# A change to a kernel

A Trainium2 kernel in raw Bass. Each change is traced through the code before it is run; then its result is given, and at the end why.

## The inputs

From the reference program:

~~~python
D_MODEL = 2048
BATCH = 1
SEQ = 256
DEPTH = 2
GRID_W = 64
CTX_LEN = 256
N_MIXERS = 2
EPS = 1e-6
GLA_HEADS = 4
GLA_KEY_DIM = D_MODEL // 2
GLA_VAL_DIM = D_MODEL
GLA_DK = GLA_KEY_DIM // GLA_HEADS
GLA_DV = GLA_VAL_DIM // GLA_HEADS
GLA_GATE_RANK = 16
GLA_GATE_NORM = 16.0
GLA_CHUNK = 64
GLA_IN_DIM = 2 * GLA_KEY_DIM + 2 * GLA_VAL_DIM
DIFF_HEAD_DIM = 128
DIFF_HEADS = D_MODEL // (2 * DIFF_HEAD_DIM)
DIFF_VAL_DIM = 2 * DIFF_HEAD_DIM
DIFF_WIDTH = DIFF_HEADS * DIFF_VAL_DIM
DIFF_IN_DIM = 4 * DIFF_WIDTH
Q_BLOCK = 128
ROPE_BASE = 10000.0
kernel_name = "hybrid_gla_diffattn_prefix_dit"
_drawn_inputs = setup_inputs
def setup_inputs(seed: int = 0) -> dict:
    key = jax.random.key(seed)
    ks = jax.random.split(key, 24)
    n_a = (DEPTH + N_MIXERS - 1) // N_MIXERS
    n_b = DEPTH // N_MIXERS
    nrm = jax.random.normal
    f32 = jnp.float32
    D = D_MODEL
    return {
        "x": nrm(ks[0], (BATCH, SEQ, D), f32),
        "c": nrm(ks[1], (BATCH, D), f32),
        "ctx": nrm(ks[2], (BATCH, CTX_LEN, D), f32),
        "c_ctx": nrm(ks[3], (D,), f32),
        "norm_w": 1.0 + 0.02 * nrm(ks[4], (DEPTH, D), f32),
        "ada_w": nrm(ks[5], (DEPTH, D, 3 * D), f32) * D ** -0.5,
        "ada_b": 0.02 * nrm(ks[6], (DEPTH, 3 * D), f32),
        "gla_w_in": nrm(ks[7], (n_a, D, GLA_IN_DIM), f32) * D ** -0.5,
        "gla_gate_a1": nrm(ks[8], (n_a, 2, D, GLA_GATE_RANK), f32) * D ** -0.5,
        "gla_gate_a2": nrm(ks[9], (n_a, 2, GLA_GATE_RANK, GLA_KEY_DIM), f32) * GLA_GATE_RANK ** -0.5,
        "gla_gate_b": 0.1 * nrm(ks[10], (n_a, 2, GLA_KEY_DIM), f32),
        "gla_gn_w": 1.0 + 0.02 * nrm(ks[11], (n_a, GLA_DV), f32),
        "gla_w_out": nrm(ks[12], (n_a, GLA_VAL_DIM, D), f32) * GLA_VAL_DIM ** -0.5,
        "diff_w_in": nrm(ks[13], (n_b, D, DIFF_IN_DIM), f32) * D ** -0.5,
        "diff_qn_w": 1.0 + 0.02 * nrm(ks[14], (n_b, 2, DIFF_HEAD_DIM), f32),
        "diff_kn_w": 1.0 + 0.02 * nrm(ks[15], (n_b, 2, DIFF_HEAD_DIM), f32),
        "diff_lam": 0.1 * nrm(ks[16], (n_b, 4, DIFF_HEAD_DIM), f32),
        "diff_subln_w": 1.0 + 0.02 * nrm(ks[17], (n_b, DIFF_VAL_DIM), f32),
        "diff_w_out": nrm(ks[18], (n_b, DIFF_WIDTH, D), f32) * DIFF_WIDTH ** -0.5,
    }
def setup_inputs(seed=0):
    import zlib
    import numpy as np
    out = dict(_drawn_inputs(seed))
    spreads = {}
    factors = {'norm_w': 3.164,
     'gla_gn_w': 5.721,
     'diff_qn_w': 8.0,
     'diff_kn_w': 8.0,
     'diff_subln_w': 8.0}
    for name, (base, spread) in spreads.items():
        noise = np.random.default_rng([zlib.crc32(name.encode()), seed]).standard_normal(out[name].shape)
        drawn = base * np.exp(spread * noise) if base else spread * noise
        out[name] = __import__('jax').numpy.asarray(drawn.astype(out[name].dtype))
    for name, factor in factors.items():
        out[name] = (out[name] * factor).astype(out[name].dtype)
    return out
~~~

## The kernel

This version passes the check below. Parts that the changes do not touch are left out, as marked.

~~~python
import math
from contextlib import ExitStack
import numpy as np
import concourse.bass as bass
from concourse import mybir
F32 = mybir.dt.float32
F32R = mybir.dt.float32r
I32 = mybir.dt.int32
ACT = mybir.ActivationFunctionType
ALU = mybir.AluOpType
AX = mybir.AxisListType
P = 128
D = 2048
NT = 4
TOK = NT * P
X0, X1, C0, C1 = range(NT)
NK = D // P
CW = 512
PAIRS = NK // 2
RING = 4
EPS = 1e-6
GRID_W = 64
ROPE_BASE = 10000.0
G_HEADS, G_DK, G_DV, G_RANK = 4, 256, 512, 16
G_NORM = 16.0
HALF = 64
A_HEADS, A_D, A_DV = 8, 128, 256
LAMBDA_INIT = 0.8 - 0.6 * math.exp(-0.3)
OUT0 = 3 * G_HEADS
DIFF = OUT0 + 4
OUT1 = DIFF + 2 * A_HEADS
CHUNKS = OUT1 + 4
QUADS = 32
HALF_COLS = D // 2
HALVES = 8
WEIGHS = HALVES * NK
GATE0, SHIFT1, SCALE1, GATE1 = range(4)
def weigh_places():
    at_ = []
# ... lines 40 to 57 stand in the diff
    for c, p, n in weigh_places():
        at_ = c * PAIRS + p
        for _ in range(n):
            m = len(table)
            if m < WEIGHS and not (m and m % NK == 0 and at_ < table[-1] + 2) and (m < 6 * NK or c > DIFF):
                table.append(at_)
    assert len(table) == WEIGHS and table[6 * NK - 1] <= (OUT0 + 3) * PAIRS + 6
    return table
WEIGH_AT = weigh_table()
SUM_AT = [WEIGH_AT[NK * i + NK - 1] - 2 for i in range(HALVES)]
SUM_OUT = [n + 4 for n in SUM_AT]
COLUMNS_AT = {SUM_AT[3] + 4: 5, SUM_AT[5] + 2: 6}
BY_ACT = range(2 * SHIFT1, 2 * GATE1)
def startup_slot(n):
    if n < 8:
        return n % 3, n // 3
    r, s = (n - 8) // 6, (n - 8) % 6
    return (3 + s, r) if s < 4 else (s - 4, 3 + r)
ACT_TILES = (9, 11, 13, 15)
def pieces(c):
    return 2 if c < OUT0 and c % 3 == 0 or DIFF <= c < OUT1 else 1
def landed(c, p):
    return 16 * (2 * sum(pieces(i) for i in range(c)) + pieces(c) * (p // RING + 1))
def out1_pair(s):
    if s < 14:
        return s // 7, s % 7
    if s < 16:
        return s - 14, 7
    return s // 8, s % 8
OUT1_DONE = (15, 16, 24, 32)
V_C, V_CCTX, V_NORM, V_GATEB, V_GN, V_LAM, V_SUB, V_ROWS = 0, 16, 32, 64, 80, 84, 88, 90
class Steps:
    def __init__(self, eng, sem):
        self.eng, self.sem, self.n = eng, sem, 0
    def step(self, ins):
        ins.then_inc(self.sem, 1)
        self.n += 1
    def wait(self):
        self.eng.wait_ge(self.sem, self.n)
def build(nc, io, out):
    with ExitStack() as ctx:
        def sb(name, shape, dt=F32):
            return ctx.enter_context(nc.sbuf_tensor(name, shape, dt))
        def sem(name):
            return ctx.enter_context(nc.semaphore(name))
# ... lines 103 to 127 left out
        stat = sb("stat", [P, 4, 8])
# ... lines 129 to 131 left out
        def view(at, *shape):
            n = int(np.prod(shape))
            v = work[:, at:at + n]
# ... lines 135 to 148 left out
        v_sb = view(2048, NT, CW)
# ... lines 150 to 161 left out
        o_sb = view(t0, NT, CW)
        o_sq = view(t0 + 2048, CW)
        at = view(t0 + 3072, 3, CW)
# ... lines 165 to 189 left out
        bank = [ctx.enter_context(nc.psum_tensor(f"bank{i}", [P, CW], F32)) for i in range(8)]
# ... lines 191 to 203 left out
        silu_ok = sem("silu_ok")
        row_ok = sem("row_ok")
        ada_used = sem("ada_used")
        mod_sum = sem("mod_sum")
        tile_in = [sem(f"tile_in{i}") for i in range(2)]
        weighed = sem("weighed")
        half_sum, half_out = sem("half_sum"), sem("half_out")
        gate_b_in = sem("gate_b_in")
        d2_ok = sem("d2_ok")
        ada_taken = sem("ada_taken")
        w_hi_ok = sem("w_hi_ok")
        w_split = sem("w_split")
        pair_done = sem("pair_done")
        acc_ok = sem("acc_ok")
        freed = [sem(f"freed{i}") for i in range(NT)]
        sq_ok = sem("sq_ok")
        mean_ok = sem("mean_ok")
        rs_ok = sem("rs_ok")
        xn_ok = sem("xn_ok")
        xt_ok = sem("xt_ok")
        xT_dve, xT_act = sem("xT_dve"), sem("xT_act")
        ident_in = sem("ident_in")
        rs_diag, rs_row_t, xr_ok = sem("rs_diag"), sem("rs_row_t"), sem("xr_ok")
        def moved(k):
            if k in ACT_TILES:
                return xT_act, ACT_TILES.index(k) + 1
            return xT_dve, k + 1 - sum(i < k for i in ACT_TILES)
        a1_t = sem("a1_t")
        hf_ok = sem("hf_ok")
        hi_ok = sem("hi_ok")
        acts_ok = sem("acts_ok")
        a1_hi_ok, a1_ok, z_ok, zT_ok = (sem(n) for n in ("a1_hi_ok", "a1_ok", "z_ok", "zT_ok"))
        logit_ok = sem("logit_ok")
        logit_out = sem("logit_out")
        ln_ok = sem("ln_ok")
        d_ok = sem("d_ok")
        e_ok = sem("e_ok")
        til_ok = sem("til_ok")
# ... lines 242 to 248 stand in the diff
        x1_ok = sem("x1_ok")
        k_ok = sem("k_ok")
        kt_t = sem("kt_t")
        kT_ok = sem("kT_ok")
        q_ok = sem("q_ok")
        qt_t = sem("qt_t")
        qT_ok = sem("qT_ok")
        s_ok = sem("s_ok")
        max_ok = sem("max_ok")
        p_ok = sem("p_ok")
        a_ok = sem("a_ok")
        at_t = sem("at_t")
        aT_ok = sem("aT_ok")
        pv_ok = sem("pv_ok")
        ut0_t, uT0_ok = sem("ut0_t"), sem("uT0_ok")
        ut_t = sem("ut_t")
        u1T_ok = sem("u1T_ok")
        lam_t, lam_pr_ok, lam_e, lam_ok = sem("lam_t"), sem("lam_pr_ok"), sem("lam_e"), sem("lam_ok")
        y_ok = sem("y_ok")
        y_out = [sem(f"y_out{i}") for i in range(2)]
        dve_step = sem("dve_step")
        act_step = sem("act_step")
        block = ctx.enter_context(nc.Block())
        CONSTS = 3 * 16 + 5
        @block.sync
        def _(sp):
            for dst, src in (
                (vec1[V_C:V_C + NK], io["c"].rearrange("o (k p) -> (o k) p", p=P)),
                (vec1[V_CCTX:V_CCTX + NK], io["c_ctx"].rearrange("(k p) -> k p", p=P)),
                (vec1[V_NORM:V_NORM + 2 * NK], io["norm_w"].rearrange("l (k p) -> (l k) p", p=P)),
            ):
                sp.dma_start(dst, src).then_inc(vec_in, 16)
            sp.dma_start(ident[:], io["ident"]).then_inc(ident_in, 16)
            sp.sem_inc(w_split, RING)
            sp.sem_inc(pair_done, RING)
            aw0 = io["ada_w"][0].rearrange("(k p) (s n) -> p k s n", p=P, n=D)
            def startup_quad(n):
# ... lines 286 to 315 left out
            def load_pair(c, p, parts):
                moves = parts(p)
                sp.wait_ge(w_split, c * PAIRS + (p + 1))
# ... lines 319 to 331 left out
            def load_chunk(c, parts, following):
                for p in range(PAIRS):
# ... lines 334 to 338 left out
                    for m in range(WEIGHS):
                        if c * PAIRS + p == (6 if m < 2 else WEIGH_AT[m - 2]):
# ... lines 341 to 363 left out
            def out0(j, following):
                load_chunk(j + OUT0, one_range(wo, j * CW), following)
            def k_and_v(h):
                return side_by_side(wd, h * A_DV + D, h * A_DV + 2 * D)
            def attention_head(h, following):
                c = h * 2 + DIFF
# ... lines 370 to 383 left out
            for h in range(1, G_HEADS - 1):
                gla_head(h, q_and_k(h + 1))
            gla_head(G_HEADS - 1, one_range(wo, 0))
# ... lines 387 to 393 left out
            def out1(i):
                def parts(p):
                    j, kp = out1_pair(i * PAIRS + p)
# ... lines 397 to 410 left out
        def _(act):
# ... lines 412 to 414 left out
            def split(c, p):
                act.wait_ge(raw_in[p % RING], landed(c, p))
                act.wait_ge(pair_done, c * PAIRS + (p + 1))
                act.activation(w_hi[:, p % RING], raw[:, p % RING], ACT.Copy).then_inc(w_hi_ok, 1)
                for i in BY_ACT:
                    if SUM_OUT[i] == c * PAIRS + p:
# ... lines 421 to 424 left out
            def rsqrt(n, width):
                act.wait_ge(mean_ok, n)
                st.step(act.activation(stat[:, 3, 0:width], stat[:, 1, 0:width], ACT.Ln))
                st.wait()
                act.activation(stat[:, 2, 0:width], stat[:, 3, 0:width], ACT.Exp, scale=-0.5).then_inc(rs_ok, 1)
            def row_squares():
                for t in range(NT):
                    act.wait_ge(x_in[t], 16)
                    act.activation(hi[:, 4 * t:4 * t + 4, :].rearrange("p k n -> p (k n)"), u[:, t, :], ACT.Square,
                                   accum_out=stat[:, 0, t:t + 1])\
# ... lines 435 to 458 left out
            def half_rows(i):
# ... lines 460 to 463 left out
                act.activation(ada_rows[rows], bank[7][rows], ACT.Copy).then_inc(half_out, 1)
# ... lines 465 to 499 left out
            def high_out0(p):
                for k in (2 * p, 2 * p + 1):
                    act.wait_ge(uT0_ok, k + 1)
                    act.wait_ge(pair_done, (OUT0 - 1) * PAIRS + (p + 1 + RING))
# ... lines 504 to 508 left out
            def gla_head(h, first):
# ... lines 510 to 513 left out
                if not first:
                    head_columns_out(h - 1)
                splits(c + 1, range(1, 4))
                for n in range(4):
                    act.wait_ge(logit_out, h * 4 + (n + 1))
                    st.step(act.activation(ln_t[:, n], bcum[:, n], ACT.Abs))
                    st.wait()
                    st.step(act.activation(ln_t[:, n], ln_t[:, n], ACT.Exp, scale=-1.0))
                    st.wait()
                    act.activation(ln_t[:, n], ln_t[:, n], ACT.Ln, bias=1.0).then_inc(ln_ok, 1)
                splits(c + 1, range(4, 6))
                decays(h, 0)
                splits(c + 1, range(6, 8))
                splits(c + 2, range(0, 2))
                decays(h, 1)
                splits(c + 2, range(2, 3))
                for t in range(NT):
                    if t == NT - 1:
                        act.wait_ge(pair_done, c * PAIRS + (2 * PAIRS + RING))
                    else:
                        act.wait_ge(acc_ok, h * 9 + (3 + t + 1))
                    act.activation(v_sb[:, t], bank[t][:], ACT.Copy).then_inc(freed[t], 1)
                splits(c + 2, range(3, 5))
                decays(h, 2)
                for p in range(5, 8):
                    split(c + 2, p)
                    if h == G_HEADS - 1:
                        high_out0(p - 5)
                decays(h, 3)
                for p in range(0, 4):
                    split(c + 3, p)
                    if h == G_HEADS - 1 and p < 3:
                        high_out0(p + 3)
                for t in range(NT):
                    if t == NT - 1:
                        act.wait_ge(pair_done, c * PAIRS + (3 * PAIRS + RING))
                    else:
                        act.wait_ge(acc_ok, c * 3 + (6 + t + 1))
# ... lines 552 to 561 stand in the diff
            for h in range(1, G_HEADS):
                gla_head(h, False)
            def load_residual():
                act.wait_ge(acts_ok, NK + 12)
                for t in range(NT):
                    src = io["x"][0] if t < C0 else io["ctx"][0]
                    act.dma_start(u[:, t, :], src[(t % 2) * P:(t % 2 + 1) * P, :]).then_inc(xres_in, 16)
            split(OUT0, 4)
            load_residual()
            split(OUT0, 5)
            high_last(0)
            high_last(1)
            split(OUT0, 6)
            high_last(2)
            high_last(3)
            split(OUT0, 7)
            def x1_columns_out(ks):
                for k in ks:
                    act.wait_ge(x1t_t, k + 1)
                    act.activation(x1T[:, k], x1_bank(k)[:], ACT.Copy).then_inc(x1T_ok, 1)
            def high1(k):
                act.wait_ge(x1s_ok, k + 1)
                for m in range(2):
                    x = slice(m * 2 * P, (m + 1) * 2 * P)
                    last = act.activation(hi[:, k, x], x1T[:, k, x], ACT.Identity, bias=mod[:, 2, k, m:m + 1])
                last.then_inc(hi_ok, 1)
            def slice_squares(j):
                for t in range(NT):
                    act.wait_ge(x1_ok, j * NT + t + 1)
                    if (j, t) != (0, 0):
                        act.wait_ge(sq_ok, NT + NT * G_HEADS + j * NT + t)
                    act.activation(x1_junk, u[:, t, j * CW:(j + 1) * CW], ACT.Square,
                                   accum_out=x1_sq[:, t, j:j + 1]).then_inc(sq_ok, 1)
            for j in range(1, 4):
                splits(j + OUT0, range(4))
                slice_squares(j - 1)
                splits(j + OUT0, range(4, 8))
                x1_columns_out(range(4 * j - 4, 4 * j))
            splits(DIFF, range(2))
            splits(DIFF, range(2, 4))
            slice_squares(3)
            rsqrt(G_HEADS + 2, NT)
            for k in range(NK):
# ... lines 605 to 609 left out
                if k >= 4 and k % 2 == 0 and k < 12:
                    split(DIFF, k // 2 + 2)
            def softmax(h, parts=range(4)):
                for i in parts:
                    act.wait_ge(max_ok, h * 4 + (i + 1))
                    act.activation(probs[:, i // 2, i % 2], bank[4 + i][:], ACT.Exp, bias=smx[:, 0, i:i + 1],
                                   scale=A_D ** -0.5, accum_out=smx[:, 1, i:i + 1]).then_inc(p_ok, 1)
            BATCH = G_HEADS + 2
            def high_out1(p):
                for k in (2 * p, 2 * p + 1):
                    if p < 7:
                        act.wait_ge(u1T_ok, p + 1)
                        act.wait_ge(pair_done, (OUT1 - 1) * PAIRS + (p + 1 + RING))
# ... lines 623 to 625 left out
            def attention_head(h, before):
                c = h * 2 + DIFF
# ... lines 628 to 643 left out
                for t in range(2):
                    act.wait_ge(freed[t], h * 2 + (DIFF + 2))
# ... lines 646 to 668 left out
            rsqrt(A_HEADS * 3 + BATCH, 2)
            high_out1(7)
            splits(OUT1 + 1, range(7, 8))
            def store(j):
                act.wait_ge(y_ok, j * 2 + 2)
                for t in range(2):
                    act.dma_start(out[0][t * P:(t + 1) * P, bass.ds(j * CW, CW)], yrow[:, 2 * (j % 2) + t]).then_inc(y_out[j % 2], 16)
            splits(OUT1 + 2, range(4))
            store(0)
            store(1)
            splits(OUT1 + 2, range(4, 8))
            splits(OUT1 + 3, range(4))
            store(2)
            splits(OUT1 + 3, range(4, 8))
            store(3)
            for i in range(2):
                act.wait_ge(y_out[i], 4 * 16)
        @block.tensor
        def _(pe):
            def startup_quads(first, last):
                for n in range(first, last):
                    slot, uses = startup_slot(n)
                    q, i = n // 8, n % 8
                    pe.wait_ge(ada_in[slot], 32 * (1 + uses))
                    if i == 0 and q == 1:
                        pe.wait_ge(lam_e, 1)
                    elif i == 0 and q >= 2:
                        pe.wait_ge(ada_taken, q - 1)
                    for j in range(4):
                        last = pe.matmul(bank[6 + q % 2][32 * j:32 * j + 32, :], silu_p[:, 2 * i + j // 2, :],
                                         quad_slot[slot][:, j, :], start=(i == 0), stop=(i == 7), skip_group_check=True)
                    last.then_inc(ada_used, 1)
            def startup_sum(q):
                pe.wait_ge(row_ok, q + 1)
                for n in range(4):
                    last = pe.matmul(bank[6 + q % 2][:, 4 * n:4 * n + 4], ada_rows[:, n * P:(n + 1) * P], sel[:, 0:4],
                                     start=(n == 0), stop=True, skip_group_check=True)
                last.then_inc(mod_sum, 1)
# ... lines 707 to 712 stand in the diff
                    pe.wait_ge(ada_taken, 5 if i < 6 else 6)
                for m in range(2 if i < 2 * GATE1 else 1):
                    for b in range(2):
                        row = 32 * (2 * (i % 2) + b)
                        last = pe.matmul(bank[7][row:row + 32, :], sel[:, 13 - m:45 - m],
                                         ada_acc[:, m, b * CW:(b + 1) * CW], start=(m == 0),
                                         stop=(m == 1 or i >= 2 * GATE1), skip_group_check=True)
# ... lines 720 to 725 stand in the diff
                last.then_inc(mod_sum, 1)
            def background(c, p):
                at_ = c * PAIRS + p
                for i in range(HALVES):
                    if SUM_AT[i] == at_:
                        half_sums(i)
                if at_ in COLUMNS_AT:
                    column_sum(COLUMNS_AT[at_])
            def gate_broadcast(b, j, cond):
                at_ = 4 + 2 * j + cond
                pe.matmul(b[:], sel[:, at_:at_ + 1].broadcast_to([P, P]), gate_sums[:], start=True, stop=True)\
                    .then_inc(gate_t, 1)
            def project_pair(c, p, tiles, rows_stationary, frees=None, acts=None, halves=range(2)):
                pe.wait_ge(w_split, c * PAIRS + (p + 1 + RING))
                for j in halves:
                    if acts is not None:
                        pe.wait_ge(acts_ok, acts + 2 * p + j + 1)
                    k, wh, wl = 2 * p + j, w_hi[:, p % RING, j], w_lo[:, p % RING, j]
                    for t in range(tiles):
                        if k == 0 and frees is not None:
                            pe.wait_ge(freed[t], frees(t))
                        x = slice(t * P, (t + 1) * P)
                        if rows_stationary:
                            ops = ((hi[:, k, x], wl), (hi[:, k, x], wh), (lo[:, k, x], wh))
                        else:
                            ops = ((wl[:, x], hi[:, k, :]), (wh[:, x], hi[:, k, :]), (wh[:, x], lo[:, k, :]))
                        for i, (a, b) in enumerate(ops):
                            last = pe.matmul(bank[t][:], a, b, start=(k == 0 and i == 0),
                                             stop=(k == NK - 1 and i == 2))
                        if k == NK - 1 and t < tiles - 1:
                            last.then_inc(acc_ok, 1)
                    if j == 1:
                        last.then_inc(pair_done, 1)
            def project(c, frees, rows_stationary, tiles=NT, acts=None, after=None):
                for p in range(PAIRS):
                    project_pair(c, p, tiles, rows_stationary, frees, acts)
                    if after is not None:
                        after(p)
# ... lines 764 to 812 left out
            pe.wait_ge(const_in, CONSTS)
            startup_quads(0, 1)
            row_transposes(8)
            startup_quads(1, 2)
            row_transposes(12)
            startup_quads(2, 3)
            lambda_sums()
            inverse_rms_row()
            startup_quads(3, 5)
            gate_weight_transposes()
            startup_quads(5, 9)
            startup_sum(0)
            for q in range(2):
                n = 8 * (q + 1)
                startup_quads(n + 1, n + 2)
                first_pair(2 * q)
                startup_quads(n + 2, n + 5)
                first_pair(2 * q + 1)
                gate_columns(q)
                startup_quads(n + 5, n + 9)
                startup_sum(q + 1)
            startup_quads(25, 26)
            first_pair(4)
            startup_quads(26, 29)
            first_pair(5, range(1))
            startup_quads(29, QUADS)
            gate_columns(2, range(8, 11))
            startup_sum(3)
            first_pair(5, range(1, 2))
            gate_columns(2, range(11, 12))
            first_pair(6)
            first_pair(7)
            gate_columns(3)
            def gate_logits(h):
                pe.wait_ge(a2_in, h * 64 + 64)
                pe.wait_ge(uT0_ok, 4 * h)
                for n in (0, 2, 1, 3):
                    rows = slice(2 * G_RANK, 4 * G_RANK) if n < 2 else slice(0, 2 * G_RANK)
# ... lines 851 to 857 stand in the diff
                return pe.matmul(out_, k_part, q_part, start=start, stop=True, skip_group_check=True)
            DIAG = {X0: (6, 0), X1: (6, 384), C0: (4, 256), C1: (5, 384)}
            def tok(v, t, n=P, at_=0):
                return v[:, t * P + at_:t * P + at_ + n]
            def unit_scores(h, n):
                pe.wait_ge(til_ok, h * 4 + (n + 1))
                if n == 0:
                    pe.wait_ge(half_out, sum(at_ < (3 * h + 1) * PAIRS + 5 for at_ in SUM_AT))
                back, first = n < 2, n == 0
                score(bank[4][:, 0:256], tok(kb, C0), qB if back else qA, first)
                score(bank[5][:, 0:256], tok(kb, C1), qA if back else qB, first)
                if back:
                    score(bank[6][:, 256:384], tok(kb, X1), tok(qh, X0), first)
                    score(bank[5][:, 256:384], tok(kb, C1), tok(qh, C0))
                else:
                    score(bank[6][:, 128:256], tok(kb, X0), tok(qh, X1))
                    score(bank[4][:, 384:512], tok(kb, C0), tok(qh, C1))
                for t in range(NT):
                    b, at_ = DIAG[t]
                    low, high = slice(0, HALF), slice(HALF, P)
                    if back:
                        score(bank[b][high, at_:at_ + HALF], k1[:, t], q1[:, t])
                        col = 256 + t * HALF
                        clears = first and t == 0
                        score(bank[7][low, col:col + HALF], tok(k2, t, HALF), tok(q2, t, HALF), clears)
                        last = score(bank[7][high, col:col + HALF], tok(k2, t, HALF, HALF), tok(q2, t, HALF, HALF),
                                     clears)
                    else:
                        score(bank[b][low, at_ + HALF:at_ + P], k1[:, t], q1[:, t])
                        score(bank[b][low, at_:at_ + HALF], tok(k2, t, HALF), tok(q2, t, HALF))
                        last = score(bank[b][high, at_ + HALF:at_ + P], tok(k2, t, HALF, HALF),
                                     tok(q2, t, HALF, HALF))
                last.then_inc(unit_done, 1)
            READ = {X0: ((C0, 0, 0), (C1, 1, 0), (X0, 2, 0), (X1, 2, 256)),
                    X1: ((C0, 0, 128), (C1, 1, 128), (X0, 2, 128), (X1, 2, 384)),
                    C0: ((C0, 0, 256), (C1, 1, 256)),
# ... lines 894 to 904 stand in the diff
                pe.wait_ge(u_ok, NT * (h + 1))
                for i in tiles:
                    if i == 3:
                        if h < G_HEADS - 1:
                            pe.wait_ge(uT0_ok, 4 * h + 1)
                        else:
                            pe.wait_ge(acts_ok, NK + 13)
                    for t in range(NT):
                        last = pe.transpose(bank[4 + i % 3][:, t * P:(t + 1) * P], o_sb[:, t, i * P:(i + 1) * P], ident[:])
                    last.then_inc(ut0_t, 1)
            def gla_head(h):
                c = h * 3
                if h > 0:
                    pe.wait_ge(d2_ok, h)
                    project(c, lambda t: c, False, after=lambda p: head_transposes(h - 1, {4: range(3), 5: range(3, 4)}[p]) if p in (4, 5) else None)
                gate_logits(h)
                project(c + 1, lambda t: c + 1, True,
                        after=lambda p: unit_scores(h, 0) if p == 5 else None)
                def after(p):
                    if p in (0, 3, 6):
                        unit_scores(h, {0: 1, 3: 2, 6: 3}[p])
                project(c + 2, lambda t: c + 2, True, after=after)
                head_outputs(h)
            for h in range(G_HEADS):
                gla_head(h)
            def block_gates(j):
                pe.wait_ge(half_out, 2)
                if j > 0:
                    pe.wait_ge(gate_ok, 2 * j)
                for cond in range(2):
# ... lines 935 to 941 stand in the diff
                    head_transposes(G_HEADS - 1, range(3))
                elif p == 4:
                    head_transposes(G_HEADS - 1, range(3, 4))
            project(OUT0, lambda t: OUT0, True, acts=NK, after=between_out0)
            def x1_transposes(ks):
                for k in ks:
                    pe.wait_ge(x1_ok, 4 * (k // 4) + 4)
                    if k % 4 == 3:
                        pe.wait_ge(x1T_ok, k - 2)
                    else:
                        pe.wait_ge(x1T_ok, k // 4 * 4)
                        pe.wait_ge(gate_ok, 2 * (k // 4) + 2)
                    if k == 14:
                        pe.wait_ge(ada_taken, 6)
                    for t in range(NT):
                        last = pe.transpose(x1_bank(k)[:, t * P:(t + 1) * P], u[:, t, k * P:(k + 1) * P], ident[:])
                    last.then_inc(x1t_t, 1)
            def later_out0(j):
                c = OUT0 + j
                def after(p):
                    if p == 3:
                        x1_transposes(range(4 * j - 4, 4 * j - 1))
                    elif p == 4:
                        x1_transposes((4 * j - 1,))
                    elif p == 6:
                        pe.wait_ge(x1T_ok, 4 * j - 1)
                        block_gates(j)
                project(c, lambda t: c, True, after=after)
            for j in range(1, 4):
                later_out0(j)
            x1_transposes((12, 13, 14))
            pe.wait_ge(rs1_diag, 1)
            pe.matmul(bank[6][:], ones[:], diag1.rearrange("p t i -> p (t i)"), start=True, stop=True).then_inc(rs1_row_t, 1)
            def frees(h, second):
                def of(t):
                    return h * 2 + (DIFF + second) if t < 2 else h + DIFF
                return of
            def key_transposes(h):
# ... lines 980 to 992 left out
            def attention_scores(h):
                pe.wait_ge(qT_ok, h + 1)
                pe.wait_ge(kT_ok, h * 2 + 2)
                pe.wait_ge(half_out, sum(at_ < (DIFF + 2 * h + 2) * PAIRS + 2 for at_ in SUM_AT))
# ... lines 997 to 1000 left out
            def weight_transposes(h):
                pe.wait_ge(a_ok, h * 2 + 2)
                for b in range(2):
                    for kt in (2 * b, 2 * b + 1):
                        for t in range(2):
                            at_ = (kt % 2) * 256 + t * P
                            last = pe.transpose(bank[4 + b][:, at_:at_ + P], probs[:, t, 0, kt * P:(kt + 1) * P], ident[:])
                    last.then_inc(at_t, 1)
            def attention_outputs(h):
                pe.wait_ge(aT_ok, h * 2 + 2)
                for t in range(2):
                    for kt in range(NT):
                        last = pe.matmul(bank[6][:, t * A_DV:(t + 1) * A_DV], aT[:, kt, t * P:(t + 1) * P],
                                         kv[:, kt, A_DV:CW], start=(kt == 0), stop=(kt == NT - 1))
                last.then_inc(pv_ok, 1)
            def output_transposes(h):
                pe.wait_ge(u_ok, NT * G_HEADS + 2 * h + 2)
# ... lines 1018 to 1022 left out
            def gate_rows(n):
                pe.wait_ge(half_out, HALVES)
# ... lines 1025 to 1027 left out
            def attention_head(h, behind):
                c = h * 2 + DIFF
# ... lines 1030 to 1044 left out
            def output_pair(s):
                j, kp = out1_pair(s)
                c, p = OUT1 + s // PAIRS, s % PAIRS
                pe.wait_ge(w_split, c * PAIRS + (p + 1 + RING))
                for e in range(2):
# ... lines 1050 to 1052 left out
                    for t in range(2):
                        b = 2 * (j % 2) + t
                        if k == 0:
                            pe.wait_ge(freed[b], (OUT1 if b < 2 else DIFF + A_HEADS) + j // 2)
# ... lines 1057 to 1064 left out
            for s in range(4 * PAIRS):
# ... lines 1066 to 1069 left out
        def _(dve):
            st = Steps(dve, dve_step)
            def complete(n, c, t, tiles=NT):
                if t == tiles - 1:
                    dve.wait_ge(pair_done, c * PAIRS + (PAIRS + RING))
                else:
                    dve.wait_ge(acc_ok, n + (t + 1))
            def low(c, p):
                dve.wait_ge(w_hi_ok, c * PAIRS + (p + 1))
                dve.tensor_tensor(w_lo[:, p % RING], raw[:, p % RING], w_hi[:, p % RING].bitcast(F32), ALU.subtract)\
                    .then_inc(w_split, 1)
                at_ = c * PAIRS + p
                for i in range(HALVES):
                    if SUM_OUT[i] == at_ and i not in BY_ACT:
                        add_half(i)
                for m in range(WEIGHS):
                    if WEIGH_AT[m] == at_:
# ... lines 1087 to 1103 left out
            def add_half(i):
# ... lines 1105 to 1107 left out
                dve.tensor_tensor(gate_sums[rows], gate_sums[rows], bank[7][rows], ALU.add).then_inc(half_out, 1)
# ... lines 1109 to 1111 left out
            def newton(width, done=None):
                v, r, s = (stat[:, i, 0:width] for i in (1, 2, 3))
# ... lines 1114 to 1126 left out
            def mean_squares(width, count):
                dve.tensor_scalar(stat[:, 1, 0:width], stat[:, 0, 0:width], 1.0 / count, EPS, ALU.mult, ALU.add)\
# ... lines 1129 to 1197 left out
            dve.tensor_tensor(ada_rows[:].rearrange("p (t i) -> p t i", t=NT), ident[:].unsqueeze(1).broadcast_to([P, NT, P]),
                              stat[:, 2, 0:NT].unsqueeze(2).broadcast_to([P, NT, P]), ALU.mult).then_inc(rs_diag, 1)
# ... lines 1200 to 1247 left out
            DIAG = {X0: (2, 0), X1: (2, 384), C0: (0, 256), C1: (1, 384)}
# ... lines 1249 to 1257 left out
            def gla_head(h, first):
# ... lines 1259 to 1271 left out
                else:
                    dve.wait_ge(u_ok, h * NT)
# ... lines 1274 to 1290 left out
                st.wait()
                unit_tildes(h, 0, (c + 1, range(4, 6)))
                lows(c + 1, range(6, 8))
                lows(c + 2, range(0, 2))
                unit_tildes(h, 1, (c + 2, ()))
                lows(c + 2, range(2, 4))
                unit_tildes(h, 2, (c + 2, range(4, 5)))
                d2 = bank[7][:, 256:512].rearrange("p (t s) -> p t s", s=HALF)
                for half in range(2):
                    r = slice(half * HALF, (half + 1) * HALF)
                    last = dve.copy_predicated(d2m[r, :, r], mask2[r].unsqueeze(1).broadcast_to([HALF, NT, HALF]), d2[r])
                last.then_inc(d2_ok, 1)
                if h < G_HEADS - 1:
                    lows(c + 2, range(5, 7))
                    unit_tildes(h, 3, (c + 2, range(7, 8)))
                    lows(c + 3, range(0, 3))
                else:
                    low(c + 2, 5)
                    low_out0(0)
                    low(c + 2, 6)
                    unit_tildes(h, 3, (c + 2, range(7, 8)))
                    low_out0(1)
                    low_out0(2)
                    for p in range(3):
                        low(c + 3, p)
                        low_out0(p + 3)
                dve.wait_ge(unit_done, h * 4 + 4)
                dve.tensor_copy(at[:, 0, 0:256], bank[4][:, 0:256])
                for t in range(NT):
                    b, col = DIAG[t]
                    last = dve.copy_predicated(d1m[:, t, :], mask1[:], bank[4 + b][:, col:col + P])
                st.step(last)
                dve.tensor_copy(at[:, 0, 384:512], bank[4][:, 384:512])
                dve.tensor_copy(at[:, 1, 0:384], bank[5][:, 0:384])
                dve.tensor_copy(at[:, 2, 128:384], bank[6][:, 128:384])
                st.wait()
                for t in range(NT):
                    b, col = DIAG[t]
# ... lines 1329 to 1341 stand in the diff
                gla_head(h, False)
            def gate_copy(n, cond):
                dve.wait_ge(gate_t, n + 1)
                dve.tensor_copy(gate_row[:, cond], bank[5 + n % 2][:]).then_inc(gate_ok, 1)
            for cond in range(2):
                gate_copy(cond, cond)
            lows(OUT0, range(4, 6))
            low_last(0)
            low_last(1)
            low(OUT0, 6)
            low_last(2)
            low_last(3)
            low(OUT0, 7)
            def after_layer0(j):
                c = j + OUT0
                if j > 0:
                    lows(c, range(4, 8))
                lows(c + 1, range(0, 3))
                if j == 1:
                    take_columns(5, 3)
                if j > 0:
                    for cond in range(2):
                        gate_copy(2 * j + cond, cond)
                if j == 3:
                    take_columns(6, 4)
                dve.wait_ge(gate_ok, 2 * j + 2)
                dve.wait_ge(xres_in, 64)
                for t in range(NT):
                    x1 = u[:, t, bass.ds(j * CW, CW)]
                    complete(j * 3 + 3 * OUT0, c, t)
                    dve.tensor_tensor(y_part[:, t % 2], bank[t][:], gate_row[:, t // 2], ALU.mult).then_inc(freed[t], 1)
                    dve.wait_ge(freed[t], c + 1)
                    dve.tensor_tensor(x1, y_part[:, t % 2], x1, ALU.add).then_inc(x1_ok, 1)
                if j < 3:
                    low(c + 1, 3)
            for j in range(4):
                after_layer0(j)
            scale_columns(1, 6)
            dve.wait_ge(sq_ok, NT + NT * G_HEADS + 4 * NT)
            st.step(dve.tensor_reduce(stat[:, 0, 0:NT], x1_sq[:], AX.X, ALU.add))
            st.wait()
            inverse_rms(G_HEADS + 2, NT, D)
            dve.tensor_tensor(diag1, ident[:].unsqueeze(1).broadcast_to([P, NT, P]),
                              stat[:, 2, 0:NT].unsqueeze(2).broadcast_to([P, NT, P]), ALU.mult).then_inc(rs1_diag, 1)
            def scaled1(k):
                dve.wait_ge(x1T_ok, k + 1)
                for m in range(2):
                    x = slice(m * 2 * P, (m + 1) * 2 * P)
                    last = dve.scalar_tensor_tensor(x1T[:, k, x], x1T[:, k, x], mod[:, 3, k, m:m + 1], bank[6][:, x],
                                                    ALU.mult, ALU.mult)
                last.then_inc(x1s_ok, 1)
            def remainder1(k):
                dve.wait_ge(hi_ok, 2 * NK + k + 1)
                for m in range(2):
                    x = slice(m * 2 * P, (m + 1) * 2 * P)
                    last = dve.scalar_tensor_tensor(lo[:, k, x], x1T[:, k, x], mod[:, 2, k, m:m + 1],
                                                    hi[:, k, x].bitcast(F32), ALU.add, ALU.subtract)
                last.then_inc(acts_ok, 1)
            low(DIFF, 3)
            dve.wait_ge(rs1_row_t, 1)
            for k in range(NK):
# ... lines 1403 to 1405 left out
                if k in (5, 7, 9, 11):
                    low(DIFF, (k + 3) // 2)
# ... lines 1408 to 1430 left out
            def squares(dst, src, groups):
                st.step(dve.tensor_tensor(dst, src, src, ALU.mult))
                st.wait()
                st.step(dve.tensor_reduce(stat[:, 0, 0:groups],
                                          flat(dst).rearrange("p (g d) -> p g d", g=groups), AX.X, ALU.add))
                st.wait()
            BATCH = G_HEADS + 2
# ... lines 1438 to 1440 left out
            def keys(h):
                c = h * 2 + DIFF
                for t in range(NT):
                    complete(h * 4 + 3 * DIFF, c, t)
                    dve.tensor_copy(kv[:, t], bank[t][:]).then_inc(freed[t], 1)
                low(c + 1, 3)
                dve.wait_ge(freed[3], h + DIFF + 1)
# ... lines 1448 to 1451 left out
                rs = stat[:, 2, 0:8].rearrange("p (t m) -> p t m", m=2)
# ... lines 1453 to 1472 left out
            def queries(h):
                c = h * 2 + (DIFF + 1)
# ... lines 1475 to 1488 left out
                for t in range(2):
                    complete(h * 4 + (3 * DIFF + 3), c, t, 2)
                    dve.tensor_copy(qg[:, t], bank[t][:]).then_inc(freed[t], 1)
                dve.wait_ge(freed[1], h * 2 + (DIFF + 2))
# ... lines 1493 to 1495 left out
                rs = stat[:, 2, 0:4].rearrange("p (t m) -> p t m", m=2)
# ... lines 1497 to 1531 left out
            def gated(h):
# ... lines 1533 to 1538 left out
                for t in range(2):
                    dve.scalar_tensor_tensor(o1[:, t], o1[:, t], stat[:, 2, t:t + 1], silu_ag[:, t], ALU.mult, ALU.mult)\
                        .then_inc(u_ok, 1)
            def attend(h):
                c = h * 2 + (DIFF + 2)
# ... lines 1544 to 1556 left out
            lows(DIFF + 1, range(0, 3))
# ... lines 1558 to 1589 left out
            def result(j):
                if j >= 2:
                    dve.wait_ge(y_out[j % 2], 32)
                for t in range(2):
                    y, b = yrow[:, 2 * (j % 2) + t], 2 * (j % 2) + t
                    if t == 0:
                        dve.wait_ge(acc_ok, j + (3 * DIFF + 4 * A_HEADS + 1))
                    else:
                        dve.wait_ge(pair_done, OUT1 * PAIRS + (OUT1_DONE[j] + RING))
                    dve.tensor_tensor(y, bank[b][:], gate1[:, j * CW:(j + 1) * CW], ALU.mult).then_inc(freed[b], 1)
                    dve.wait_ge(freed[b], (OUT1 if b < 2 else DIFF + A_HEADS) + j // 2 + 1)
# ... lines 1601 to 1613 left out
def constants():
    n = 2 * P
    row = np.repeat(np.arange(n // GRID_W), GRID_W).astype(np.float32)
    col = np.tile(np.arange(GRID_W), n // GRID_W).astype(np.float32)
    half = A_D // 2
    freq = (np.float32(ROPE_BASE) ** (-np.arange(0, half, 2, dtype=np.float32) / np.float32(half))).astype(np.float32)
    ang = np.concatenate([row[:, None] * freq] * 2 + [col[:, None] * freq] * 2, axis=1)
# ... lines 1621 to 1646 left out
~~~

## The check

Each version is built for the chip and then run in the instruction-level simulator with its race detector on. The run must end, and the outputs must be finite and agree with the reference within bounds. A version can fail by a data race, a semaphore race, a deadlock, NaN or inf, wrong values, a read of memory that it has not written, or a refusal by the build. The simulator fills memory that was never written with NaN and refuses most reads of bytes that still belong to an earlier tile.

## Change 1, to the kernel above

~~~diff
--- before.py
+++ after.py
@@ -40,18 +40,21 @@
     for h in range(G_HEADS):
         c = 3 * h
         if h > 0:
-            at_ += [(c, 4, 2), (c, 5, 2), (c, 6, 2), (c, 7, 2), (c + 1, 0, 1), (c + 1, 1, 1)]
+            at_ += [(c, 5, 1 if h < 3 else 2), (c, 6, 1), (c, 7, 1), (c + 1, 0, 1), (c + 1, 1, 1)]
         at_ += [(c + 1, 3, 1), (c + 1, 7, 2), (c + 2, 0, 1), (c + 2, 1, 1), (c + 2, 3, 1)]
         if h < G_HEADS - 1:
-            at_ += [(c + 2, 6, 2), (c + 3, 0, 1), (c + 3, 1, 1)]
-    at_ += [(OUT0, 4, 2), (OUT0, 5, 2), (OUT0, 6, 1), (OUT0, 7, 2), (OUT0 + 1, 0, 2), (OUT0 + 1, 1, 2)]
+            at_ += [(c + 2, 6, 2 if h < 2 else 1), (c + 3, 0, 1)]
+            at_ += [(c + 3, 1, 1)] if h < 2 else []
+            at_ += [(c + 3, 3, 3)]
+        if h == 0:
+            at_ += [(c + 3, 4, 2), (c + 3, 5, 1)]
+    at_ += [(OUT0, 3, 4), (OUT0, 5, 2), (OUT0, 6, 1), (OUT0, 7, 2), (OUT0 + 1, 0, 1), (OUT0 + 1, 1, 1)]
     for c in (OUT0 + 1, OUT0 + 2):
-        at_ += [(c, 4, 2), (c, 5, 2), (c, 6, 2), (c, 7, 2), (c + 1, 0, 2), (c + 1, 1, 2)]
-    at_ += [(OUT0 + 3, 4, 2), (OUT0 + 3, 5, 2), (OUT0 + 3, 6, 2)]
-    at_ += [(DIFF + 1, 0, 2), (DIFF + 1, 1, 2)]
+        at_ += [(c, 3, 1), (c, 4, 2), (c, 5, 2), (c, 6, 2), (c, 7, 2), (c + 1, 0, 1), (c + 1, 1, 1)]
+    at_ += [(OUT0 + 3, 3, 1), (OUT0 + 3, 4, 2), (OUT0 + 3, 5, 1)]
     for h in range(1, A_HEADS - 1):
         c = DIFF + 2 * h
-        at_ += [(c, 7, 2), (c + 1, 0, 2), (c + 1, 1, 1)]
+        at_ += [(c, 1, 1), (c, 7, 2), (c + 1, 0, 2), (c + 1, 1, 1)]
     return at_
 def weigh_table():
     table = []
@@ -242,7 +245,6 @@
         unit_done = sem("unit_done")
         at_ok = sem("at_ok")
         o_ok = sem("o_ok")
-        o_out = sem("o_out")
         g_ok = sem("g_ok")
         u_ok = sem("u_ok")
         gate_t, gate_ok = sem("gate_t"), sem("gate_ok")
@@ -552,10 +554,10 @@
                     act.activation(silu_g[:, t], bank[t][:], ACT.Silu).then_inc(freed[t], 1)
                 log_and_exp()
                 for t in range(NT):
-                    act.wait_ge(o_out, h * 4 + (t + 1))
+                    act.wait_ge(o_ok, h * 4 + (t + 1))
                     if t > 0:
                         act.wait_ge(sq_ok, h * NT + (NT + t))
-                    act.activation(o_sq, o_sb[:, t], ACT.Square, accum_out=stat[:, 0, t:t + 1])\
+                    act.activation(o_sq, bank[4 + t][:], ACT.Square, accum_out=stat[:, 0, t:t + 1])\
                         .then_inc(sq_ok, 1)
                 rsqrt(h + 2, NT)
             gla_head(0, True)
@@ -707,6 +709,7 @@
             def half_sums(i):
                 pe.wait_ge(weighed, NK * (i + 1))
                 pe.wait_ge(half_out, i)
+                pe.wait_ge(u_ok, NT * min(SUM_AT[i] // PAIRS // 3, G_HEADS))
                 if i == 0:
                     pe.wait_ge(ada_taken, 4)
                 if i >= 4:
@@ -720,6 +723,7 @@
                 last.then_inc(half_sum, 1)
             def column_sum(sums):
                 pe.wait_ge(half_out, 2 * sums - 6)
+                pe.wait_ge(u_ok, NT * G_HEADS)
                 for n in range(4):
                     last = pe.matmul(bank[7][:, 8 * n:8 * n + 8], ada_rows[:, n * P:(n + 1) * P], sel[:, 4:12],
                                      start=(n == 0), stop=True, skip_group_check=True)
@@ -851,7 +855,7 @@
                     if n == 3:
                         pe.wait_ge(logit_out, h * 4 + 1)
                     elif n == 0:
-                        pe.wait_ge(o_out, h * 4)
+                        pe.wait_ge(u_ok, h * NT)
                     pe.matmul(bank[4 + n % 3][:], a2[rows, (n % 2) * P:(n % 2 + 1) * P], zT[rows],
                               start=True, stop=True).then_inc(logit_ok, 1)
             def score(out_, k_part, q_part, start=False):
@@ -894,11 +898,11 @@
                     C1: ((C0, 0, 384), (C1, 1, 384))}
             def head_outputs(h):
                 pe.wait_ge(at_ok, h + 1)
+                pe.wait_ge(d2_ok, h + 1)
+                pe.wait_ge(half_out, sum(at_ < (3 * h + 3) * PAIRS for at_ in SUM_AT))
                 for t in range(NT):
-                    if t == 3:
-                        pe.wait_ge(o_out, h * 4 + 1)
                     for i, (kt, b, col) in enumerate(READ[t]):
-                        last = pe.matmul(bank[4 + t % 3][:], at[:, b, col:col + P], v_sb[:, kt, :],
+                        last = pe.matmul(bank[4 + t][:], at[:, b, col:col + P], v_sb[:, kt, :],
                                          start=(i == 0), stop=(i == len(READ[t]) - 1))
                     last.then_inc(o_ok, 1)
             def head_transposes(h, tiles=range(4)):
@@ -935,7 +939,7 @@
                     gate_broadcast(bank[5 + cond], j, cond)
             def between_out0(p):
                 if p == 1:
-                    pe.wait_ge(o_out, NT * G_HEADS)
+                    pe.wait_ge(u_ok, NT * G_HEADS)
                     block_gates(0)
                 elif p == 3:
                     pe.wait_ge(gate_ok, 2)
@@ -1329,13 +1333,10 @@
                     last = dve.tensor_tensor(at[:, b, col:col + P], d1m[:, t, :], d2m[:, t, :], ALU.add)
                 last.then_inc(at_ok, 1)
                 low(c + 3, 3)
-                for t in range(NT):
-                    dve.wait_ge(o_ok, h * 4 + (t + 1))
-                    dve.tensor_copy(o_sb[:, t], bank[4 + t % 3][:]).then_inc(o_out, 1)
                 dve.wait_ge(sq_ok, h * NT + 2 * NT)
                 inverse_rms(h + 2, NT, G_DV)
                 for t in range(NT):
-                    dve.scalar_tensor_tensor(o_sb[:, t], o_sb[:, t], stat[:, 2, t:t + 1],
+                    dve.scalar_tensor_tensor(o_sb[:, t], bank[4 + t][:], stat[:, 2, t:t + 1],
                                              silu_g[:, t], ALU.mult, ALU.mult).then_inc(u_ok, 1)
             gla_head(0, True)
             for h in range(1, G_HEADS):
~~~

### Trace

**Step 1. The diff, hunk by hunk.**
- `weigh_places`: new positions and counts, hence new `WEIGH_AT`, `SUM_AT`, `SUM_OUT`, `COLUMNS_AT`.
- Semaphore `o_out` removed.
- ACT `gla_head`: squares wait on `o_ok` and read `bank[4 + t]` instead of `o_sb`.
- `half_sums`, `column_sum`: an added `u_ok` wait before bank 7 is written.
- `gate_logits`: `u_ok` for `o_out`.
- `head_outputs`: added `d2_ok` and `half_out` waits; outputs go to banks 4..7, not 4..6.
- `between_out0`: `u_ok` for `o_out`.
- DVE `gla_head`: the copy from PSUM to `o_sb` goes; the gated product reads `bank[4 + t]`.

**Step 2. The new table.** Places as `c * 8 + p`, count after each.
- h=0: 11 (1), 15 (3), 16 (4), 17 (5), 19 (6), 22 (8), 24 (9), 25 (10), 27 (13), 28 (15), 29 (16). `WEIGH_AT[15]` = 29.
- h=1: 29 and 30 fall under `at_ < table[-1] + 2` and are dropped. 31 (17), 32, 33, 35 (20), 39 (22), 40, 41, 43 (25), 46 (27), 48, 49 (29), 51 (32).
- h=2: 53 (33), 54, 55, 56, 57 (37), 59 (38), 63 (40), 64, 65, 67 (43), 70 (44), 72 (45), 75 (48).
- h=3: 77 (50), 78, 79, 80, 81 (54), 83 (55), 87 (57), 88, 89, 91 (60). Then 99 (64).
- 101 (66), 102 (67), 103 (69), 104, 105 (71), 107 (72), 108 (74), 109 (76), 110 (78), 111 (80). `WEIGH_AT[79]` = 111.
- 112 < 113 is dropped; 113 (81), 115 (82), 116..119 (90), 120, 121 (92), 123 (93), 124 (95), 125 (96).
- From chunk 18 on: six per head, with two dropped after entry 111 at 184; entry 127 lands at 232.

Length is 128 and `table[95]` = 125 ≤ 126, so both assertions hold. `SUM_AT` = 27, 49, 73, 97, 109, 123, 182, 230. `SUM_OUT` = 31, 53, 77, 101, 113, 127, 186, 234. `COLUMNS_AT` = {101: 5, 125: 6}.

**Step 3. Bank 7 in the heads: can a half sum overwrite an output still being read?** Half 0 at 27 waits `u_ok` ≥ 4·min(27//8//3, 4) = 4; half 1 at 49 waits 8; half 2 at 73 waits 12; half 3 at 97 waits 16. Each value is reached only when DVE has read all four banks of the preceding head. In the other direction, `head_outputs(1)` waits `half_out` ≥ 1, heads 2 and 3 wait 2 and 3, and `d2_ok` h+1 covers the 256:512 columns. The `u_ok` and `half_out` waits keep the two uses apart.

**Step 4. Do those waits hang in the heads?** Half 1 follows pair 49 and needs `weighed` ≥ 32, given by DVE in `low` at 51, the `low(c + 3, 3)` that stands before the gated product. Its split needs pair 47 only. `u_ok` 8 then needs `sq_ok`, from ACT on `o_ok`, issued by `head_outputs(1)` before chunk 6. Halves 2 and 3 repeat this at 75 and 99. `between_out0(1)` issues `block_gates(0)` after `u_ok` 16, which feeds the first `gate_copy` pair. No cycle appears.

**Step 5. ACT and DVE on banks 4..7.** Both read the same bank, and the Trainium skill's PSUM page says reads against reads on one bank and quadrant also collide. DVE waits `sq_ok` ≥ h·NT + 2·NT, i.e. all four squares completed, before `scalar_tensor_tensor`. That instruction has a single tensor input from PSUM, with `silu_g` as the other tensor, which is legal. `gate_logits(h)` waits `u_ok` h·NT before bank 4. These accesses are ordered.

**Step 6. Three or four weighs at one place.** The slot waits of the ada loads are in left-out lines, so nothing is concluded from them.

**Step 7. Column sum 5.** It is placed at 101 and waits `half_out` ≥ 4. Half 3 (97) is copied out by ACT in `split` at `SUM_OUT[3]` = 101, which precedes the matmuls of pair 101. `mod_sum` is given. DVE takes the columns with `take_columns(5, 3)`.

**Step 8. Half 4: who gives `ada_taken` 5, and when?** `half_sums(4)` runs
`pe.wait_ge(ada_taken, 5 if i < 6 else 6)`.
Half 0 already waits for 4, the four startup takes, so the fifth is `take_columns(5, 3)` (its body is left out; the counts 4, 5, 6 match). In `after_layer0(1)`, c = 13, the order is:
`lows(c, range(4, 8))` → 108..111, `lows(c + 1, range(0, 3))` → 112, 113, 114, then `take_columns(5, 3)`.
So `ada_taken` 5 requires `low` at 114, which waits `w_hi_ok` ≥ 115, the ACT split of 114.

**Step 9. Can ACT split 114?** ACT runs in program order. i = 4 is in `BY_ACT` = range(2, 6), and `SUM_OUT[4]` = 113. Inside `split(14, 1)`, after the `w_hi_ok` increment, the `BY_ACT` branch runs `half_rows(4)`, which copies `bank[7]` out and must follow `half_sum` 5 (that wait is in a left-out line). `half_sum` 5 comes from PE's half 4. ACT therefore stops in 113 and never reaches 114.

**Step 10. The same cycle without the hidden wait.** `split` at 114 also waits `pair_done` ≥ 115. With the initial RING of 4, that means 111 pairs finished, through pair 110. PE calls `background` with 109, so it stops on `ada_taken` 5 with at most pairs 0..109 done and `pair_done` at most 114. One short: 114 < 115.
The cycle is: PE at half 4 → DVE `take_columns` → DVE `low(14, 2)` → ACT `split(14, 2)` → PE pair 110.

**Step 11. Is the constant off, given that the earlier version passes?** The old places give (14, 0), 112, as entry 79: counts reach 64 at 101, then 103 (66), 104 (68), 105 (70), 108..111 (78), 112 (80). Old `SUM_AT[4]` = 110 and `SUM_OUT[4]` = 114. Pair 110 was done before the stop, `pair_done` reached 115, and ACT issued the high half of 114 before waiting in `half_rows`. DVE could finish `low` 114 and take the columns. The old schedule sat exactly on the limit; the new one is one pair too early.

**Step 12. Remaining places.** Half 5 at 123 needs the same `ada_taken` 5. Half 6 at 182 needs 6, from `after_layer0(3)`, well before. Neither adds a fault ahead of half 4.

**Step 13. Weighing.** The PSUM hand-over through `u_ok`, `d2_ok` and `half_out` closes. The moved schedule does not: at chunk 13, pair 5, PE, DVE and ACT should wait on one another on every schedule. The forecast is a deadlock before any output is written.

Verdict before the run: it deadlocks (chance of passing: 4 in 100).

### Result

The version deadlocked.

~~~text
DeadlockException: Deadlock detected!
simulate(): machine quiescent with 40 timeline(s) still parked — deadlock:
  core 0 I-11949: parked on SemWait { wait: SyncWait { sync_type: semaphore, id: 136, ant_name: Some("half_sum"), wait_mode: sem_ge_imm, wait_value: Some(5), wait_reg: None }, receive_overhead_ns: 11 }
  core 0 I-13742: parked on SemWait { wait: SyncWait { sync_type: semaphore, id: 96, ant_name: Some("barrier_Pool_Activation_PE_DVE_SP_gather"), wait_mode: sem_ge_imm, wait_value: Some(4), wait_reg: None }, receive_overhead_ns: 8 }
  core 0 I-2082: parked on SemWait { wait: SyncWait { sync_type: semaphore, id: 136, ant_name: Some("half_sum"), wait_mode: sem_ge_imm, wait_value: Some(5), wait_reg: None }, receive_overhead_ns: 4 }
  core 0 I-616: parked on SemWait { wait: SyncWait { sync_type: semaphore, id: 135, ant_name: Some("weighed"), wait_mode: sem_ge_imm, wait_value: Some(81), wait_reg: None }, receive_overhead_ns: 0 }
  core 0 I-6663: parked on SemWait { wait: SyncWait { sync_type: semaphore, id: 140, ant_name: Some("ada_taken"), wait_mode: sem_ge_imm, wait_value: Some(5), wait_reg: None }, receive_overhead_ns: 29 }
[cut]
~~~

## Trying a fix

Steps 8 to 10 found this cycle. PE's `half_sums(4)` at 109 is parked on `ada_taken` 5; a `half_sum` 5 wait is ACT's `half_rows(4)` at 113. The other `half_sum` 5 and `weighed` 81 likely concern entry 80, also at 113. `take_columns(5, 3)` must therefore precede `low` at 112, not follow 114.

~~~diff
--- before.py
+++ after.py
@@ -1358,7 +1358,7 @@
                 if j > 0:
                     lows(c, range(4, 8))
-                lows(c + 1, range(0, 3))
                 if j == 1:
                     take_columns(5, 3)
+                lows(c + 1, range(0, 3))
                 if j > 0:
                     for cond in range(2):
~~~

Column sum 5 is issued at 101, so its take can run after `low` at 111, the same `low` that completes `weighed` 80. PE then gets `ada_taken` 5 without needing anything from 112 to 114, and ACT leaves 113. `take_columns(6, 4)` stays: half 5 needs only 5, and column sum 6 at 125 precedes it. The main risk is a hidden bank 7 conflict at the moved sums 182 and 230, whose neighbours are partly left out. Chance of passing: 80 in 100.

The patched version passed the check.

The run bears out the cause and shows no other fault. The patch cures the cycle and keeps the new table and the bank hand-over; on DVE the lows of 112 to 114 now stand behind the column take. "must therefore precede `low` at 112" is too strong: just before `low` at 113 should also do, since 112 needs only `pair_done` 113. The readings marked likely are guesses at left-out lines. The patched version was not run on a chip.

## Why change 1 failed

The rule comes from the code: a wait must not hold back work that its own producer depends on through the in-order engines. Before the change, entry 79 at 112 put half 4 one pair later, and no weigh stood at 113, so DVE could reach the columns without half 4. The same semaphore cycle would hang a chip (not run); the Trainium skill's page on debugging hangs lists unsatisfiable waits as a cause.

The trace in hindsight. Steps 8 to 10 decided it. Step 9 rested on a left-out wait in `half_rows`; the parked `half_sum` ≥ 5 supports it. Step 10's cycle holds by the printed waits if `take_columns(5, 3)` gives the fifth increment and PE runs half 4 before pair 110 (the call of `background` is in left-out lines), though DVE probably parks one place earlier, at 113, on a left-out wait of weigh 80, the 81st. Step 8 inferred from the counts 4, 5, 6 that `take_columns(5, 3)` gives the fifth increment; the pass after moving only that call bears this out. The patched version shows no second fault in the bank hand-over for the simulator; step 6's slot waits also raised none there.

To carry over. When a schedule table moves a wait or the work that feeds it, recompute every position derived from it and check that each wait is fed by work that the in-order engines can reach without anything that stands behind that wait.
